# A change to a kernel

A Trainium2 kernel in raw Bass. Each change is traced through the code before it is run; then its result is given, and at the end why.

## The inputs

From the reference program:

~~~python
D_MODEL = 1024
BATCH = 1
SEQ = 512
DEPTH = 1
GRID_W = 64
CTX_LEN = 256
MIX_W = D_MODEL
NA_HEADS = 8
NA_HEAD_DIM = 64
NA_W = NA_HEADS * NA_HEAD_DIM
NA_KH = 8
NA_KW = 16
SGU_GROUPS = 8
SGU_W = MIX_W - NA_W
SGU_GROUP_DIM = SGU_W // SGU_GROUPS
SGU_CHUNK = 128
IN_COLS = 3 * NA_W + 2 * SGU_W
N_GROUPS = 4
EXPERTS_PER_GROUP = 4
N_EXPERTS = N_GROUPS * EXPERTS_PER_GROUP
TOP_K = 2
D_EXPERT = D_MODEL // 2
N_MOD = 6
EPS = 1e-6
DEPTH_2 = 2
D_MIX = D_MODEL
D_CONV = D_MIX // 4
D_LRU = D_MIX // 4
D_ATTN = D_MIX // 2
CONV_KERNEL = 31
LRU_HEADS = 4
LRU_HEAD_DIM = D_LRU // LRU_HEADS
LRU_CONV = 4
LRU_C = 8.0
HEAD_DIM = 64
N_Q_HEADS = D_ATTN // HEAD_DIM
N_KV_HEADS = 2
GQA_REP = N_Q_HEADS // N_KV_HEADS
KV_DIM = N_KV_HEADS * HEAD_DIM
WINDOW = 128
BLOCK = 128
REL_BUCKETS = 32
REL_MAX_DIST = 128
D_FF = 2816
ALPHA = (2.0 * DEPTH_2) ** 0.25
BETA = (8.0 * DEPTH_2) ** -0.25
LN_EPS = 1e-5
D_IN = 2 * D_CONV + 2 * D_LRU + D_ATTN + 2 * KV_DIM
def setup_inputs(seed=0):
    out = dict(first_inputs(seed))
    for name, value in second_inputs(seed + 1).items():
        if name != "x":
            out[name + "_2"] = value
    return out
def setup_inputs(seed=0):
    import zlib
    import numpy as np
    out = dict(_drawn_inputs(seed))
    spreads = {}
    factors = {'q_gain': 8.0,
     'k_gain': 8.0,
     'rpb': 8.0,
     'sgu_ln': 200.0,
     'sgu_b': 200.0,
     'out_gain': 16.587,
     'rg_b': 200.0,
     're_b': 200.0,
     'conv_dw_b_2': 8.0,
     'conv_ln_g_2': 3.138,
     'conv_ln_b_2': 8.0,
     'lru_conv_b_2': 3.857,
     'lru_ba_2': 64.0,
     'lru_bx_2': 31.638,
     'attn_sinks_2': 23.436,
     'rg_w': 2.889,
     're_w': 3.533,
     'w1': 2.746,
     'rel_bias_2': 2.782}
    for name, (base, spread) in spreads.items():
        noise = np.random.default_rng([zlib.crc32(name.encode()), seed]).standard_normal(out[name].shape)
        drawn = base * np.exp(spread * noise) if base else spread * noise
        out[name] = __import__('jax').numpy.asarray(drawn.astype(out[name].dtype))
    for name, factor in factors.items():
        out[name] = (out[name] * factor).astype(out[name].dtype)
    return out
~~~

## The kernel

This version passes the check below. Parts that the changes do not touch are left out, as marked.

~~~python
import concourse.bass as bass
from concourse import mybir
from contextlib import ExitStack
import numpy as np
import math
f32 = mybir.dt.float32
f32r = mybir.dt.float32r
ALU = mybir.AluOpType
ACT = mybir.ActivationFunctionType
AX = mybir.AxisListType
ds = bass.ds
P = 128
SEQ = 512
D = 1024
KC = D // P
TB = SEQ // P
HALF = 512
LAYERS = 2
D_FF = 2816
FC = D_FF // P
# ... lines 21 to 38 left out
CTX = 256
CB_ = CTX // P
EPS = 1e-6
NCOL = 5
NB_ROWS = 8
GRID = 64
# ... lines 45 to 47 left out
WCOLS = 32
# ... lines 49 to 51 left out
W_FROM = [0, 8, 24, 32]
# ... lines 53 to 57 left out
ADA_K = KC // 2
N_FIRST = N_WIN + 8
class Tile:
    def __init__(self, at, pairs=0):
        self.at, self.pairs, self.slot = at, pairs, at % 2
# ... lines 63 to 66 left out
class DistanceRows:
    def __init__(self, nc, room, sem, A, PS):
        self.nc, self.A, self.PS = nc, A, PS
# ... lines 70 to 78 left out
    def stores(self, sp):
        sp.wait_ge(self.ready, 1)
        sp.dma_start(self.rows.rearrange("h (g r) w -> (h g) r w", g=P // QH), self.by_dist.unsqueeze(1).to_broadcast([P, QH, DIST])).then_inc(self.stored, 16)
# ... lines 82 to 85 left out
    def vector(self, dve):
        dve.wait_ge(self.loaded, 48)
        self.nc.vector.tensor_copy(self.wide.rearrange("p (h g) -> p h g", h=QH), self.relb.unsqueeze(2).to_broadcast([32, QH, P // QH])).then_inc(self.widened, 1)
# ... lines 89 to 94 left out
def shared(nc, ctx):
    S = Shared()
    sb = lambda n, shape, dt=f32: ctx.enter_context(nc.sbuf_tensor(n, shape, dt))
    sem = lambda n: ctx.enter_context(nc.semaphore(n))
    S.xtok = sb("xtok", [P, TB, D])
# ... lines 100 to 104 left out
    S.ident = sb("identity", [P, P])
    S.PS = ctx.enter_context(nc.psum_tensor("PS", [P, 8, 512], f32))
# ... lines 107 to 109 left out
def first_block(nc, ctx0, S, A, stop=None):
    xtok, xT_hi, xT_lo, raw, whi, wlo, ident, PS = S.xtok, S.xT_hi, S.xT_lo, S.raw, S.whi, S.wlo, S.ident, S.PS
# ... lines 112 to 114 left out
    def sem(n):
        own_sems.append(nc.alloc_semaphore(n))
        return own_sems[-1]
    def sb(c, n, shape, dt=f32):
        return c.enter_context(nc.sbuf_tensor(n, shape, dt))
    def load_tile(sp, t, src):
        if t.plus(-1) > 0:
            sp.wait_ge(w_lo, t.plus(-1))
        sp.dma_start(raw[:, t.slot, :].rearrange("p (a n) -> p a n", n=src.shape[-1]), src).then_inc(w_loaded[t.slot], 16)
    def split_hi(t):
# ... lines 125 to 127 left out
        nc.scalar.activation(whi[:, t.slot, :], raw[:, t.slot, :], ACT.Copy).then_inc(w_hi, 1)
# ... lines 129 to 136 left out
    XT = (xT_hi, xT_lo)
    ga_row = sb(ctx, "ga_row", [P, D])
    modT = sb(ctx, "modT", [P, 2, KC, 2])
    eps6 = sb(ctx, "eps6", [P, 1])
    ssum = sb(ctx, "sum_of_squares", [P, 8])
    tmp = sb(ctx, "evac_tmp1", [P, 2, SEQ])
    out_gT = sb(ctx, "out_gainT", [P, KC])
    rpad_rows = nc.dram_tensor("rpb_rows", [8, NDR * RP], f32, kind="Internal").ap()
    skewed = nc.dram_tensor("rpb_skewed", [8, (P + 1) * SKEW], f32, kind="Internal").ap()
    v_rows = nc.dram_tensor("v_rows", [SEQ, HALF], f32, kind="Internal").ap()
    ys = nc.dram_tensor("expert_rows", [MAX_BLOCKS * P, D], f32, kind="Internal").ap()
    xs_rows = nc.dram_tensor("slot_rows", [(MAX_BLOCKS + 1) * P, D], f32, kind="Internal").ap()
# ... lines 149 to 157 stand in the diff
    xn = nbt[:, :, :].rearrange("p h n -> p (h n)").rearrange("p (b n) -> p b n", n=D)
    ada = ExitStack()
    wada = sb(ada, "wada", [P, AR, ADA_K, D])
# ... lines 161 to 179 stand in the diff
            sp.dma_start(c2[:, :, :], A["cT"]).then_inc(s_c, 16)
# ... lines 181 to 228 stand in the diff
                    nc.scalar.activation(a_whi[:, p % 4, :], wada[:, i % AR, k, :], ACT.Copy).then_inc(a_hi, 1)
                    if p % KC == 2:
                        rows_out(n - 1)
                    if n == 3 and p % KC >= 4:
                        if p % KC == 4:
# ... lines 234 to 250 stand in the diff
        def _(dve):
            V = nc.vector
            def section_out(n):
                kind, sec, dst = turns[n]
# ... lines 255 to 320 stand in the diff
                    for part in (a_whi, a_wlo):
                        for h in range(2):
                            last = nc.tensor.matmul(PS[0:4, 2 * (n % 2) + h, :], c4[:, kc, :], part[:, p % 4, h * HALF:(h + 1) * HALF], start=kc == 0 and part is a_whi, stop=kc == KC - 1 and part is a_wlo, skip_group_check=True)
# ... lines 324 to 329 stand in the diff
    v_tok = sb(keep, "v_tok", [P, TB + CB_, HALF])
    ug = sb(keep, "u_gelu", [P, TB, HALF])
    vs = sb(keep, "vs_tok", [P, TB, HALF])
    NK = SEQ + CTX
    k_hi = sb(keep, "k_hi1", [P, 8, NK], f32r)
    qk_gain = sb(keep, "qk_gain", [P, 2])
    proj = ExitStack()
    q_tok = sb(proj, "q_tok", [P, TB, HALF])
    k_tok = sb(proj, "k_tok", [P, TB + CB_, HALF])
    sqb = sb(proj, "square_buf", [P, TB, HALF])
    hsum = sb(proj, "head_sums", [P, 3, TB * 8])
    ln_row = sb(proj, "sgu_ln_row", [P, HALF])
    nbm = sb(proj, "nb_mask", [P, 3, WCOLS])
    s_tab, s_vst, s_skew = sem("nb_table"), sem("v_stored"), sem("rows_skewed")
    hcT = ExitStack()
    hc_hi = sb(hcT, "hc_hi", [P, KC, CTX], f32r)
    hc_lo = sb(hcT, "hc_lo", [P, KC, CTX], f32r)
    HC = (hc_hi, hc_lo)
    def chunk(i):
        kc, of_ctx = i % KC, i // KC
        src = PS[:, 4 + kc // 2, kc % 2 * CTX:(kc % 2 + 1) * CTX] if of_ctx else PS[:, kc, :]
        parts = (hc_hi[:, kc, :], hc_lo[:, kc, :]) if of_ctx else (xT_hi[:, kc, :], xT_lo[:, kc, :])
# ... lines 352 to 358 stand in the diff
            nc.scalar.activation(full, src, ACT.Identity, bias=b, scale=s)
        nc.scalar.activation(hi, src, ACT.Identity, bias=b, scale=s).then_inc(hi1, 1)
    def modulate_dve(dve, i):
        src, b, s, (hi, lo), full = chunk(i)
        if i % 2 == 1:
            dve.drain()
        dve.wait_ge(hi1, i + 1)
        if i % 2 == 1:
            nc.vector.tensor_scalar(full, src, s, b, ALU.mult, ALU.add)
            dve.drain()
        nc.vector.tensor_tensor(lo, full, hi.bitcast(f32), ALU.subtract).then_inc(rd1, 1)
    tr1, hi1, rd1, evac1 = sem("h_tr"), sem("h_hi"), sem("h_ready"), sem("proj_evac")
    nv, nr, lnv = sem("head_sq"), sem("head_root"), sem("vs_norm")
    s_ctx, s_row, s_cr, s_nx = sem("ctx_loaded"), sem("proj_rows"), sem("ctx_root"), sem("ctx_normed")
    with nc.Block() as block:
        @block.sync
        def _(sp):
            sp.dma_start(xn[:, TB:, :], A["ctx"][0].rearrange("(b p) d -> p b d", p=P)).then_inc(s_ctx, 16)
            sp.dma_start(ln_row[:, :], A["sgu_ln"][0].partition_broadcast(P)).then_inc(s_row, 16)
            sp.dma_start(qk_gain[:, :], A["qk_gainT"]).then_inc(s_row, 16)
            for n in range(2, N_WIN):
                w_in_tile(sp, n)
# ... lines 381 to 387 stand in the diff
            pool.wait_ge(s_skew, 16 * 8)
            for h in range(8):
                for kind, off in enumerate((0, -8, -16)):
                    skew = bass.AP(skewed.tensor, h * (P + 1) * SKEW + 7 * RP + GRID - 1 + off, [[SKEW, P], [RP, NB_ROWS], [1, WCOLS]])
                    pool.dma_start(nbt[:, h, kind * WIN:(kind + 1) * WIN].rearrange("p (k c) -> p k c", c=WCOLS), skew).then_inc(s_tab, 16)
            pool.wait_ge(evac1, 3)
            pool.dma_start(v_rows.rearrange("(b p) d -> p b d", p=P), v_tok[:, 0:TB, :]).then_inc(s_vst, 16)
            pool.wait_ge(s_tab, 16 * 25)
            for h in range(8):
                t = nbt[:, h, :].rearrange("p (v k c) -> p v k c", v=3, c=WCOLS)
                nc.gpsimd.tensor_tensor(t, t, nbm[:, :, :].unsqueeze(2).to_broadcast([P, 3, NB_ROWS, WCOLS]), ALU.add)
# ... lines 399 to 409 stand in the diff
                t = Tile(n)
                if g == 0:
                    pe.wait_ge(rd1, 2 * kp + 2)
                if n == 2:
                    pe.wait_ge(rd1, KC)
                    pe.wait_ge(s_nx, 1)
                    for kc in range(KC):
                        for b in range(CB_):
                            last = nc.tensor.transpose(PS[:, 4 + kc // 2, (kc % 2 * CB_ + b) * P:(kc % 2 * CB_ + b + 1) * P], xn[:, TB + b, kc * P:(kc + 1) * P], ident[:, :])
                        last.then_inc(tr1, 1)
# ... lines 420 to 424 left out
                src, nb = (XT, TB) if g < NCOL else (HC, CB_)
                for kk in range(2):
                    kc = 2 * kp + kk
                    for b in range(nb):
                        last = product(PS[:, 4 * (g % 2) + b, :], src, (slice(None), kc, slice(b * P, (b + 1) * P)), W, (slice(None), t.slot, slice(kk * HALF, (kk + 1) * HALF)), kc == 0, kc == KC - 1)
                last.then_inc(w_used, 1)
        @block.scalar
        def _(act):
# ... lines 433 to 438 left out
            for b in range(CB_):
                nc.scalar.activation(hc_lo[:, 4 * b:4 * b + 4, :].rearrange("p a n -> p (a n)"), xn[:, TB + b, :], ACT.Square, accum_out=ssum[:, TB + b:TB + b + 1])
            act.drain()
            nc.scalar.activation(ssum[:, TB:TB + CB_], ssum[:, TB:TB + CB_], ACT.Sqrt, bias=eps6[:, 0:1], scale=1.0 / D).then_inc(s_cr, 1)
            dst = [(q_tok[:, :, :], ACT.Copy), (k_tok[:, 0:TB, :], ACT.Copy), (v_tok[:, 0:TB, :], ACT.Copy), (ug[:, :, :], ACT.Gelu_apprx_tanh),
                   (vs[:, :, :], ACT.Gelu_apprx_tanh), (k_tok[:, TB:, :], ACT.Copy), (v_tok[:, TB:, :], ACT.Copy)]
            for g in range(7):
                for kp in range(4):
# ... lines 447 to 452 left out
                    if kp == 2 and g in (1, 2, 6):
# ... lines 454 to 456 left out
                        nc.scalar.activation(hsum[:, r, 0:w], hsum[:, r, 0:w], ACT.Sqrt, bias=eps6[:, 0:1], scale=1.0 / HD).then_inc(nr, 1)
                    if kp == 2 and g == 5:
                        act.wait_ge(lnv, 1)
                        nc.scalar.activation(ssum[:, 0:TB], ssum[:, 0:TB], ACT.Sqrt, bias=eps6[:, 0:1]).then_inc(lnv, 1)
# ... lines 461 to 465 left out
        def _(dve):
# ... lines 467 to 496 left out
            def vs_norm(step):
# ... lines 498 to 501 left out
                if step == 1:
# ... lines 503 to 505 left out
                    V.tensor_copy(ssum[:, 0:TB], sqb[:, 1, 0:2 * TB].rearrange("p (b v) -> p b v", v=2)[:, :, 1]).then_inc(lnv, 1)
# ... lines 507 to 552 left out
    with nc.Block() as block:
        @block.sync
        def _(sp):
            sp.dma_start(wsT[:, :, :], A["sgu_wT"]).then_inc(s_w, 16)
            sp.dma_start(bsT[:, :], A["sgu_bT"]).then_inc(s_w, 16)
            for b in range(TB):
                for j in range(2):
                    src = bass.AP(v_rows.tensor, (4 * j * GRID + W_FROM[b]) * HALF, [[GRID * HALF, 4], [HALF, WCOLS], [1, HALF]])
                    sp.dma_start(v_win[b][:, j * HALF:(j + 1) * HALF], src).then_inc(s_vw, 16)
# ... lines 562 to 584 left out
        def _(act):
# ... lines 586 to 604 left out
            nc.scalar.activation(ssum[:, 0:TB], ssum[:, 0:TB], ACT.Sqrt, bias=eps6[:, 0:1], scale=1.0 / HALF).then_inc(sgr, 1)
# ... lines 606 to 657 left out
    with nc.Block() as block:
# ... lines 659 to 662 left out
        def _(sp):
            S.distance_rows.loads(sp)
            sp.wait_ge(s_z, 1)
            sp.dma_start(ys[MIN_BLOCKS * P:, :].rearrange("(j p) d -> p j d", p=P),
                         vs[:, 0:2, :].rearrange("p a n -> p (a n)").unsqueeze(1).to_broadcast([P, MAX_BLOCKS - MIN_BLOCKS, D])).then_inc(s_zd, 16)
# ... lines 668 to 715 left out
        def _(act):
# ... lines 717 to 722 left out
            for u in range(PAIRS_):
# ... lines 724 to 728 left out
                nc.scalar.activation(pT[:, u % 2, 0, :, :].rearrange("p j q -> p (j q)"), PS[:, 4, :], ACT.Copy).then_inc(a_pt, 1)
        @block.vector
        def _(dve):
# ... lines 732 to 753 left out
            def finish(u):
                h = u // 2
                dve.wait_ge(a_o, u + 1)
                at = u % 2 * 2
                V.tensor_tensor(ona[:, at:at + 2, h * HD:(h + 1) * HD], PS[:, 6 + u % 2, 0:2 * P].rearrange("p (b d) -> p b d", d=P)[:, :, h % 2 * HD:(h % 2 + 1) * HD],
                                dn[:, u % 4, :].unsqueeze(2).to_broadcast([P, 2, HD]), ALU.mult).then_inc(a_oo, 1)
# ... lines 760 to 769 left out
    s_n, s_rows, s_sum = sem("mrg_norm"), sem("mrg_rows_out"), sem("mrg_rows_summed")
    MERGE_ORDER = [4, 5, 6, 7, 0, 1, 2, 3]
    s_z2, s_xsz = sem("zeros_set_again"), sem("slots_cleared")
    with nc.Block() as block:
        @block.gpsimd
        def _(pool):
            nc.gpsimd.memset(sqb[:, 0:2, :], 0.0).then_inc(s_z2, 1)
            pool.wait_ge(s_z2, 1)
            pool.dma_start(xs_rows.rearrange("(j p) d -> p j d", p=P),
                           sqb[:, 0:2, :].rearrange("p a n -> p (a n)").unsqueeze(1).to_broadcast([P, MAX_BLOCKS + 1, D])).then_inc(s_xsz, 16)
            pool.wait_ge(s_xsz, 16)
        @block.sync
        def _(sp):
            for n in range(2, 8):
                w_out_tile(sp, n)
            for k, row in enumerate((1, 0)):
                sp.wait_ge(w_lo, N_WIN + 7 + k)
                sp.dma_start(raw[:, k, :], late_rows[row, :].partition_broadcast(P)).then_inc(s_late_in, 16)
            sp.wait_ge(s_late_in, 32)
        @block.scalar
        def _(act):
            def turn(i):
# ... lines 792 to 797 left out
                nc.scalar.activation(xT_hi[:, kc, :], PS[:, 4 + i % 4, :], ACT.Copy, scale=out_gT[:, kc:kc + 1]).then_inc(hi5, 1)
# ... lines 799 to 807 left out
            nc.scalar.activation(ssum[:, 0:TB], ssum[:, 0:TB], ACT.Sqrt, bias=eps6[:, 0:1], scale=1.0 / HALF).then_inc(s_sr, 1)
# ... lines 809 to 819 left out
        def _(dve):
# ... lines 821 to 858 left out
            for b in range(TB):
                dve.wait_ge(s_rows, b + 1)
                residual(b, 1)
        @block.tensor
        def _(pe):
            def transposes(i):
                kc = MERGE_ORDER[i]
                src = ug if kc >= 4 else ona
# ... lines 867 to 872 left out
            for n in range(8):
# ... lines 874 to 878 left out
                for b in range(TB):
# ... lines 880 to 882 left out
                    if n == 7:
                        last.then_inc(s_rows, 1)
# ... lines 885 to 912 left out
    def load_up(sp, s, e, n):
        src = A["w1" if n < 4 else "w3"][0, e, n % 4 * 2 * P:(n % 4 + 1) * 2 * P, :].rearrange("a (p k) n -> p (a k) n", p=P)
        sp.dma_start(e_raw(s).rearrange("p (a n) -> p a n", n=D_EXP), src).then_inc(e_ld[s % RAW], 16)
    def load_down(sp, s, e, k):
        src = A["w2"][0, e, k * P:(k + 1) * P, :].rearrange("a (k p) n -> p (a k) n", p=P)
        sp.dma_start(e_raw(s).rearrange("p (a n) -> p a n", n=D), src).then_inc(e_ld[s % RAW], 16)
# ... lines 919 to 929 left out
    class At:
        def __init__(self, j, n, back=0, turns=None):
# ... lines 932 to 934 left out
            turns = turns if turns is not None else 0 if self.first else j - (1 + back)
# ... lines 936 to 940 left out
        near, last = [engine.value_load(plan[0:1, at:at + 1], min_val=EXPERTS - 2, max_val=MAX_BLOCKS) for at in (26, 25)]
# ... lines 942 to 958 left out
    lower = sb(rt, "before", [P, P])
# ... lines 960 to 977 left out
    with nc.Block() as block:
        @block.sync
        def _(sp):
            for d, n in ((rw[:, :, :], "router_w"), (lower[:, :], "before"), (first4[:, :], "first4"), (jrow[:, :], "jrow")):
                sp.dma_start(d, A[n]).then_inc(q_ld, 16)
            sp.dma_start(rbT[0:4, :], A["rg_b"][0].unsqueeze(1)).then_inc(q_ld, 16)
            sp.dma_start(rbT[4:20, :], A["re_b"][0].rearrange("g e -> (g e)").unsqueeze(1)).then_inc(q_ld, 16)
# ... lines 985 to 991 left out
            sp.dma_start(gf_row[:, :], late_rows[2, :].partition_broadcast(P)).then_inc(gf_loaded, 16)
# ... lines 993 to 1002 left out
        def _(act):
            def expert_hi(n):
                t = At(0, n)
                act.wait_ge(e_ld[t.slot % RAW], t.loads)
                nc.scalar.activation(e_whi(t.slot), e_raw(t.slot), ACT.Copy).then_inc(e_hi, 1)
            for kc in range(0, KC, 2):
                act.wait_ge(q_tr, kc + 1)
                nc.scalar.activation(hfT[:, kc, :], PS[:, kc, :], ACT.Copy).then_inc(q_ev, 1)
            for b in range(TB):
                act.wait_ge(q_n, b + 1)
                nc.scalar.activation(hf_hi[:, b, :], hf[:, b, :], ACT.Copy).then_inc(q_hh, 1)
# ... lines 1014 to 1022 left out
            for h in range(2):
                act.wait_ge(q_in, h + 1)
                nc.scalar.activation(xs_tok[:, h * HALF:(h + 1) * HALF], PS[:, 6 + h, :], ACT.Copy).then_inc(q_xs, 1)
# ... lines 1026 to 1055 left out
        def _(dve):
# ... lines 1057 to 1114 left out
            TT(r80[:, 4, 0:TB, :], of_group(lg)[:, :, 0:4], by_set(top_1)[:, :, 0:1].to_broadcast([P, TB, 4]), ALU.subtract).then_inc(q_e1, 1)
# ... lines 1116 to 1151 left out
            TT(in_first[:, :, :], jrow[:, :].unsqueeze(1).to_broadcast([P, TB, P]), r1[:, 0, :].unsqueeze(2).to_broadcast([P, TB, P]), ALU.is_equal).then_inc(q_slots, 1)
# ... lines 1153 to 1188 left out
    with nc.Block() as block:
# ... lines 1190 to 1281 left out
        def _(act):
            def store(n, done):
                act.wait_ge(e_used, done)
                act.wait_ge(e_st, 16 * n)
                nc.scalar.activation(yb[:, :], PS[:, 6:8, :].rearrange("p a n -> p (a n)"), ACT.Copy).then_inc(e_y, 1)
                act.wait_ge(e_y, n + 1)
                act.dma_start(ys[ds(n * P - P, P), :], yb[:, :]).then_inc(e_st, 16)
            def hi(t):
# ... lines 1290 to 1292 left out
                nc.scalar.activation(e_whi(t.slot), e_raw(t.slot), ACT.Copy).then_inc(e_hi, 1)
            def rows_hi(n):
                act.wait_ge(e_xt, n)
                nc.scalar.activation(xs_hi[:, :, :].rearrange("p k n -> p (k n)"), PS[:, 0:2, :].rearrange("p a n -> p (a n)"), ACT.Copy).then_inc(e_xh, 1)
            def hidden_hi(n):
                act.wait_ge(e_tr, n)
                nc.scalar.activation(hT_hi[:, :, :].rearrange("p k n -> p (k n)"), PS[:, 4, :], ACT.Copy).then_inc(e_hh, 1)
# ... lines 1300 to 1303 left out
            for h in range(2):
                act.wait_ge(*((e_half, 1) if h == 0 else (e_xt, 1)))
                nc.scalar.activation(xs_hi[:, 4 * h:4 * h + 4, :].rearrange("p k n -> p (k n)"), PS[:, h, :], ACT.Copy).then_inc(e_xh if h else e_half_hi, 1)
# ... lines 1307 to 1386 left out
    s_first = sem("first_scaled")
    s_ga = [sem(f"y_rows{b}") for b in range(TB)]
    with nc.Block() as block:
# ... lines 1390 to 1396 left out
        def _(dve):
            V = nc.vector
            for b in range(TB):
                dve.wait_ge(s_first, b + 1)
# ... lines 1401 to 1406 left out
        def _(act):
            for b in range(TB):
                act.wait_ge(s_ga[b], 32)
                nc.scalar.activation(yA[:, b, :], yA[:, b, :], ACT.Copy, scale=gates[:, 0, b:b + 1]).then_inc(s_first, 1)
# ... lines 1411 to 1420 left out
CUT = SEQ // 2
# ... lines 1422 to 1429 left out
def second_block(nc, ctx, S, A, out):
    xtok, xT_hi, xT_lo, ident, PS = S.xtok, S.xT_hi, S.xT_lo, S.ident, S.PS
    whi, wlo = S.whi, S.wlo
    def sem(n):
        return ctx.enter_context(nc.semaphore(n))
    def sb(c, n, shape, dt=f32):
        return c.enter_context(nc.sbuf_tensor(n, shape, dt))
# ... lines 1437 to 1441 left out
    def load_tile(sp, t, src):
        if t.n >= 4:
            sp.wait_ge(w_lo, t.room)
        sp.dma_start(raw[t.n % 4].rearrange("p (a n) -> p a n", n=src.shape[-1]), src).then_inc(w_loaded[t.n % 4], 16)
    def split_hi(t):
# ... lines 1447 to 1449 left out
        nc.scalar.activation(t.hi, raw[t.n % 4], ACT.Copy).then_inc(w_hi, 1)
# ... lines 1451 to 1457 left out
    XT = (xT_hi, xT_lo)
# ... lines 1459 to 1478 left out
    def ffn_tile(s, k, h=None, turns=0):
# ... lines 1480 to 1482 left out
        if k < 2 * UP_HEAD:
            at = FC - 12 + 2 * (k - 2)
# ... lines 1485 to 1487 left out
        if k < 64:
            at = 2 * (k - 60)
# ... lines 1490 to 1535 left out
    def norm_rows(sp, s):
        if s:
            sp.wait_ge(ln_done, 2 * s)
        sp.dma_start(g_row[:, :], A["ln_g_2"][s // 3, s % 3, :].partition_broadcast(P)).then_inc(rows_loaded, 16)
        sp.dma_start(b_row[:, :], A["ln_b_2"][s // 3, s % 3, :].partition_broadcast(P)).then_inc(rows_loaded, 16)
    def sums(b, h):
        at = xtok[:, b, h * HALF:(h + 1) * HALF]
# ... lines 1543 to 1558 left out
    def ln_finish_dve(dve, s, half, rows_done=None):
        at = slice(2 * half, 2 * half + 2)
# ... lines 1561 to 1577 left out
        for kc in (0, 4, 1, 5, 2, 6, 3, 7):
# ... lines 1579 to 1581 left out
    def turn_act(act, s, half, kc):
        src, cols = turned(half, kc)
# ... lines 1584 to 1587 left out
        nc.scalar.activation(xT_hi[:, kc, cols], src, ACT.Copy).then_inc(xT_hi_ready, 1)
    def turn_dve(dve, s, half, kc):
        src, cols = turned(half, kc)
        n = (2 * s + half) * KC
        dve.wait_ge(xT_hi_ready, n + kc + 1)
        nc.vector.tensor_tensor(xT_lo[:, kc, cols], src, xT_hi[:, kc, cols].bitcast(f32), ALU.subtract).then_inc(xT_ready, 1)
# ... lines 1594 to 1600 left out
    def ffn(s):
# ... lines 1602 to 1604 left out
        with ExitStack() as c:
# ... lines 1606 to 1624 left out
            with nc.Block() as block:
                @block.sync
                def _(sp):
# ... lines 1628 to 1639 left out
                    if final:
                        rows = out[0].rearrange("(b p) d -> p b d", p=P)
                        for b in range(TB):
                            sp.wait_ge(rows_final, b + 1)
                            sp.dma_start(rows[:, b, :], xtok[:, b, :]).then_inc(stored, 16)
                        sp.wait_ge(stored, 16 * TB)
                @block.scalar
                def _(act):
                    def unit(w):
# ... lines 1649 to 1653 left out
                        nc.scalar.activation(h_hi[:, ds(w.i, 1), w.cols], hsum[:, w.two:w.two + 1, 0:w.width], ACT.Copy).then_inc(f["h_hi_ready"], 1)
# ... lines 1655 to 1815 left out
    def mixer(s):
# ... lines 1817 to 1820 left out
        with ExitStack() as c:
# ... lines 1822 to 1856 left out
            def diag(k, ch):
                at = (2 * k + ch) % 8
# ... lines 1859 to 1868 left out
            with nc.Block() as block:
                @block.sync
                def _(sp):
                    sp.dma_start(small[:, :, 0:42], A["mix_small_2"][l]).then_inc(m["small_loaded"], 16)
                    sp.dma_start(sink_l[:, :], A["attn_sinks_2"][l, :].partition_broadcast(P)).then_inc(m["small_loaded"], 16)
# ... lines 1874 to 1877 left out
                    for ch in range(2):
                        for hh in range(2):
                            for dst, src in ((gate_a, "lru_wa_2"), (gate_x, "lru_wx_2")):
                                sp.dma_start(dst[hh * HD:(hh + 1) * HD, ch, hh * HD:(hh + 1) * HD], A[src][l, 2 * ch + hh]).then_inc(m["gates_loaded"], 16)
# ... lines 1882 to 1989 left out
                def _(dve):
# ... lines 1991 to 2003 left out
                    def gated(half):
                        at = slice(half * CUT, (half + 1) * CUT)
# ... lines 2006 to 2009 left out
                    def tap(k, half=None):
                        at = slice(0, SEQ) if half is None else slice(half * CUT, (half + 1) * CUT)
# ... lines 2012 to 2089 left out
            with nc.Block() as block:
# ... lines 2091 to 2101 left out
                def _(pe):
                    def scores(u):
                        p, at = u % 2, 2 * (u % 2)
# ... lines 2105 to 2158 left out
                def _(act):
# ... lines 2160 to 2168 left out
                    for u in range(QH + 1):
# ... lines 2170 to 2176 left out
                        if u >= 1:
# ... lines 2178 to 2180 left out
                            nc.scalar.activation(pT[:, (u - 1) % 2, 1, :, :], PS[:, 5, :].rearrange("k (b q) -> k b q", q=P), ACT.Copy).then_inc(m["pt_out1"], 1)
# ... lines 2182 to 2187 left out
                        if u == 6:
                            act.wait_ge(m["scan_out"], l + 1)
                            nc.scalar.activation(xT_hi[:, 2:4, :], xc[:, :, :], ACT.Copy).then_inc(m["y_hi"], 1)
# ... lines 2191 to 2193 left out
                def _(dve):
# ... lines 2195 to 2217 left out
                    def normalised(u):
                        dve.wait_ge(m["o_done"], U + u + 1)
                        h = u // 2 + 4 * (u % 2)
                        V.tensor_tensor(o_tok[:, :, h * HD:(h + 1) * HD], PS[:, 6 + u % 2, :].rearrange("q (b d) -> q b d", d=P)[:, :, u % 2 * HD:(u % 2 + 1) * HD],
                                        dsum[:, u % 4, :].unsqueeze(2).to_broadcast([P, TB, HD]), ALU.mult).then_inc(m["o_out"], 1)
# ... lines 2223 to 2259 left out
            with nc.Block() as block:
# ... lines 2261 to 2266 left out
                def _(act):
                    for kc in range(4):
                        act.wait_ge(m["otr_done"], l * 4 + kc + 1)
                        nc.scalar.activation(xT_hi[:, 4 + kc, :], PS[:, kc, :], ACT.Copy).then_inc(m["y_hi"], 1)
# ... lines 2271 to 2275 left out
                    nc.scalar.activation(xT_hi[:, 0:2, :], sq[:, :, :], ACT.Copy).then_inc(m["silu_out"], 1)
# ... lines 2277 to 2320 left out
                def _(pe):
# ... lines 2322 to 2325 left out
                    def out_rows(n, blocks, start, stop):
# ... lines 2327 to 2335 left out
                        for b in blocks:
                            for kk in range(2):
                                last = product(PS[:, (0 if half else 4) + b, :], XT, (slice(None), 2 * kp + kk, slice(b * P, (b + 1) * P)), (t.hi, t.lo), (slice(None), slice(kk * HALF, (kk + 1) * HALF)),
# ... lines 2339 to 2356 left out
def constants():
    i = np.arange(P)
    at = np.arange(3 * P)
    distance = np.maximum(2 * P - 1 - at, 0)
    exact = REL_BUCKETS // 2
    large = exact + (np.log(np.maximum(distance, 1).astype(np.float32) / exact) / math.log(REL_MAX_DIST / exact) * (REL_BUCKETS - exact)).astype(np.int32)
    bucket = np.where(distance < exact, distance, np.minimum(large, REL_BUCKETS - 1))
    back = 2 * P - 1 - at
    kcol = np.arange(WCOLS)[None, :]
    starts = [(np.clip(QCOLS * b + np.arange(P) % QCOLS - KW // 2, 0, GRID - KW)[:, None], W_FROM[b]) for b in (0, 1, 3)]
    wide = lambda row: np.ascontiguousarray(np.broadcast_to(row.astype(np.float32), (P, row.size)))
    return {
        "ident": np.eye(P, dtype=np.float32),
# ... lines 2370 to 2376 stand in the diff
    }
PAIRS = [h for c in range(4) for h in (c, c + 4)]
def laid_out(inputs):
    g = lambda n: np.asarray(inputs[n])
    c = np.ascontiguousarray
    A = {n: g(n) for n in (
        "x", "ctx", "w_ada", "b_ada", "w_in", "rpb", "sgu_ln", "w_out", "rg_b", "re_b", "w1", "w3", "w2", "ffn_w_gate_2", "ffn_w_up_2",
        "ffn_w_down_2", "ln_g_2", "ln_b_2", "lru_wa_2", "lru_wx_2", "w_out_2")}
    A["cT"] = c(np.stack([g("c")[0], g("c_ctx")], 0).reshape(2, KC, P).transpose(2, 1, 0))
    A["b_adaT"] = c(g("b_ada")[0].reshape(6, KC, P).transpose(2, 0, 1))
    A["out_gainT"] = c(g("out_gain")[0].reshape(KC, P).T)
    A["qk_gainT"] = c(np.stack([np.tile(g("q_gain")[0], 2), np.tile(g("k_gain")[0], 2)], 1))
    A["sgu_wT"] = c(g("sgu_w")[0].transpose(2, 0, 1))
    A["sgu_bT"] = c(g("sgu_b")[0].T)
    A["router_w"] = c(np.concatenate([g("rg_w")[0], g("re_w")[0].transpose(1, 0, 2).reshape(D, EXPERTS)], 1).reshape(KC, P, GROUPS + EXPERTS).transpose(1, 0, 2))
    A["lnT_2"] = c(np.stack([g("ln_g_2"), g("ln_b_2")], 2).reshape(LAYERS, 3, 2, KC, P).transpose(0, 4, 1, 2, 3))
    w = g("w_in_2")
    wq = w[:, :, 1024:1536].reshape(LAYERS, D, QH, HD)[:, :, PAIRS].reshape(LAYERS, D, QH * HD)
    A["w_in_2"] = c(np.concatenate([w[:, :, :1024], wq, w[:, :, 1536:]], 2))
# ... lines 2396 to 2399 left out
    A["mix_small_2"] = c(np.concatenate(rows, 1).reshape(LAYERS, 42, 2, P).transpose(0, 3, 2, 1))
    A.update(constants())
    return A
def build(nc, A, out):
    with ExitStack() as ctx:
        S = shared(nc, ctx)
        first_block(nc, ctx, S, A)
        second_block(nc, ctx, S, A, out)
def kernel(**inputs):
# ... lines 2409 to 2411 left out
    arrays, A = {}, {}
    for name, a in laid_out(inputs).items():
        arrays["in_" + name] = a
        A[name] = nc.dram_tensor("in_" + name, a.shape, mybir.dt.from_np(a.dtype), kind="ExternalInput").ap()
# ... lines 2416 to 2418 left out
~~~

## The check

Each version is built for the chip and then run in the instruction-level simulator with its race detector on. The run must end, and the outputs must be finite and agree with the reference within bounds. A version can fail by a data race, a semaphore race, a deadlock, NaN or inf, wrong values, a read of memory that it has not written, or a refusal by the build. The simulator fills memory that was never written with NaN and refuses most reads of bytes that still belong to an earlier tile. The race detector takes semaphore waits and drains, with what follows from them, as order. Queue order serves between TensorE's matmuls and transposes, except in the row-tile case below; on another engine it does not order a compute instruction's write after an earlier compute instruction's read, whatever the distance. It also counts as data races, when nothing orders them, two engines on one PSUM bank and 32-partition quadrant, reads included; two matmuls from different row tiles of one tiling mode into one bank and quadrant; and two Pool instructions in which different Q7 cores both read or both write the same 16 partitions, the cores being counted from each operand's start partition. A wait on an engine's compute instruction covers its earlier compute instructions. Most reads of SBUF or PSUM bytes last written under another tensor's name are refused, padding included.

## Change 1, to the kernel above

~~~diff
--- before.py
+++ after.py
@@ -149,9 +149,9 @@
     s_in, s_c, s_cb, s_scb = sem("x_loaded"), sem("c_loaded"), sem("c_silu"), sem("c_bcast")
     AR = 4
     s_aw = [sem(f"ada_w{k}") for k in range(AR)]
-    s_brow, s_x = sem("ada_bias_rows"), sem("x_in")
+    s_brow, s_x = [sem(f"ada_bias_row{k}") for k in range(2)], sem("x_in")
     s_cl, a_hi, a_lo, a_used, s_first = sem("c_parts"), sem("ada_hi"), sem("ada_lo"), sem("ada_used"), sem("ada_first_tiles")
-    s_rows, s_wide, s_out, s_bias = sem("ada_rows"), sem("ada_spread"), sem("ada_out"), sem("ada_bias")
+    s_rows, s_wide, s_out, s_xn = sem("ada_rows"), sem("ada_spread"), sem("ada_out"), sem("x_normed")
     s_rt, s_rpb, s_rpr, s_rps = sem("ssum_root"), sem("rpb_in"), sem("rpb_rows_sem"), sem("rpb_pad")
     under = ctx.enter_context(ExitStack())
     nbt = sb(under, "nb_bias", [P, 8, 3 * WIN])
@@ -161,19 +161,20 @@
     sc2 = sb(ada, "silu_c", [P, KC, 2])
     c2 = sb(ada, "c_in", [P, KC, 2])
     c4 = sb(ada, "silu_c_parts", [P, KC, 4], f32r)
-    b_adaT = sb(ada, "b_adaT", [P, 6, KC])
     rpad = sb(ada, "rpb_padded", [8 * NDR, RP])
-    cond_sum = sb(ada, "cond_sum", [4, P + 2])
+    cond_sum = sb(ada, "cond_sum", [5, P + 2])
     shf_new, scf_new, gf_new = [sb(ada, n, [P, D]) for n in ("shf_new", "scf_new", "gf_new")]
     late_rows = nc.dram_tensor("late_rows", [3, D], f32, kind="Internal").ap()
     s_late, s_late_out = sem("late_rows_ready"), sem("late_rows_stored")
-    four_rows = sb(ada, "four_rows", [4, 2, D])
+    five_rows = sb(ada, "five_rows", [5, 2, D])
     a_whi, a_wlo = (t[:, :, :].rearrange("p k n -> p (k n)").rearrange("p (s n) -> p s n", n=D) for t in (xT_hi, xT_lo))
     w_in_cols = [0, 1, 2, 3, 4, 1, 2]
     def w_in_tile(sp, n):
         load_tile(sp, Tile(n), A["w_in"][0, n % 4 * 2 * P:(n % 4 + 1) * 2 * P, w_in_cols[n // 4] * HALF:(w_in_cols[n // 4] + 1) * HALF].rearrange("(k p) n -> p k n", p=P))
     turns = [("f", 0, 0), ("f", 1, 1), ("r", 3, shf_new), ("r", 4, scf_new), ("r", 5, gf_new), ("r", 2, ga_row)]
-    pieces = lambda n: range(KC * (n - 1), KC * n)
+    WHOLE = 2
+    pieces = lambda n: range(KC * (n - WHOLE), KC * (n - WHOLE + 1))
+    EARLY, LATE = (0, 1, 4, 5), (2, 3, 6, 7)
     with nc.Block() as block:
         @block.sync
         def _(sp):
@@ -181,48 +182,53 @@
             for n, (_, sec, _) in enumerate(turns):
                 for h in range(2):
                     i = 2 * n + h
-                    if i == 2:
-                        for _, bsec, row in turns[2:]:
-                            sp.dma_start(row[:, :], A["b_ada"][0, bsec * D:(bsec + 1) * D].partition_broadcast(P)).then_inc(s_brow, 16)
-                    if i == 4:
+                    if i == 6:
                         sp.dma_start(xtok[:, :, :], A["x"][0].rearrange("(b p) d -> p b d", p=P)).then_inc(s_x, 16)
                     if i >= AR:
-                        if i - AR < 2:
+                        if i - AR < 2 * WHOLE:
                             sp.wait_ge(s_first, i - AR + 1)
                         else:
-                            sp.wait_ge(a_lo, ADA_K * (i - AR - 1))
+                            sp.wait_ge(a_lo, ADA_K * (i - AR - 2 * WHOLE + 1))
                     sp.dma_start(wada[:, i % AR, :, :], A["w_ada"][0, h * ADA_K * P:(h + 1) * ADA_K * P, sec * D:(sec + 1) * D].rearrange("(k p) n -> p k n", p=P)).then_inc(s_aw[i % AR], 16)
             for n in range(2):
                 w_in_tile(sp, n)
         @block.gpsimd
         def _(pool):
             nc.gpsimd.memset(rpad[:, :], 0.0)
+            nc.gpsimd.memset(five_rows[:, :, :], 0.0)
             nc.gpsimd.memset(eps6[:, :], EPS)
             pool.drain().then_inc(s_rps, 1)
         @block.scalar
         def _(act):
+            def bias_row(n):
+                sec = turns[n][1]
+                act.dma_start(five_rows[4:5, n % 2, :], A["b_ada"][0:1, sec * D:(sec + 1) * D]).then_inc(s_brow[n % 2], 16)
             def rows_out(n):
+                if n >= WHOLE:
+                    act.wait_ge(a_used, KC * (n - WHOLE + 1))
+                else:
+                    act.wait_ge(s_first, 2 * n + 2)
                 if n:
-                    act.wait_ge(a_used, KC * n)
-                else:
-                    act.wait_ge(s_first, 2)
-                if n >= 2:
-                    act.wait_ge(s_wide, n - 1)
-                m = 4 if n else 2
-                nc.scalar.activation(four_rows[0:m, n % 2, :], PS[0:m, 2 * (n % 2):2 * (n % 2) + 2, :].rearrange("p a n -> p (a n)"), ACT.Copy).then_inc(s_rows, 1)
+                    act.wait_ge(s_wide, n)
+                    if n + 1 < len(turns):
+                        bias_row(n + 1)
+                m = 4 if n >= WHOLE else 2
+                nc.scalar.activation(five_rows[0:m, n % 2, :], PS[0:m, 2 * (n % 2):2 * (n % 2) + 2, :].rearrange("p a n -> p (a n)"), ACT.Copy).then_inc(s_rows, 1)
             act.dma_start(ident[:, :], A["ident"]).then_inc(s_in, 16)
             act.dma_start(out_gT[:, :], A["out_gainT"]).then_inc(s_x, 16)
             act.dma_start(cond_sum[:, :], A["cond_sum"]).then_inc(s_in, 16)
             act.wait_ge(s_c, 16)
             nc.scalar.activation(sc2[:, :, :], c2[:, :, :], ACT.Silu).then_inc(s_cb, 1)
-            act.dma_start(b_adaT[:, :, :], A["b_adaT"]).then_inc(s_bias, 16)
             act.drain()
             nc.scalar.activation(c4[:, :, 0:2], sc2[:, :, :], ACT.Copy).then_inc(s_cl, 1)
             act.wait_ge(s_rps, 1)
             act.dma_start(rpad[:, 48:79], A["rpb"][0].rearrange("h r w -> (h r) w")).then_inc(s_rpb, 16)
-            for n in range(1, len(turns)):
+            bias_row(0)
+            bias_row(1)
+            rows_out(0)
+            for n in range(WHOLE, len(turns)):
                 for p in pieces(n):
-                    i, k = 2 + p // ADA_K, p % ADA_K
+                    i, k = 2 * WHOLE + p // ADA_K, p % ADA_K
                     act.wait_ge(s_aw[i % AR], 16 * (i // AR + 1))
                     if p >= 4:
                         act.wait_ge(a_used, p - 3)
@@ -234,17 +240,19 @@
                             act.wait_ge(s_x, 32)
                         b = p % KC - 4
                         nc.scalar.activation((whi, wlo)[b // 2][:, b % 2, :], xtok[:, b, :], ACT.Square, accum_out=ssum[:, b:b + 1])
-                    if n == 4 and p % KC == 4:
+                    if n == 4 and p % KC == 0:
                         act.drain()
                         nc.scalar.activation(ssum[:, 0:TB], ssum[:, 0:TB], ACT.Sqrt, bias=eps6[:, 0:1], scale=1.0 / D).then_inc(s_rt, 1)
-                    if n == 5 and p % KC == 4:
                         act.wait_ge(s_rpb, 16)
                         act.dma_start(rpad_rows.rearrange("h (r w) -> (h r) w", w=RP), rpad[:, :]).then_inc(s_rpr, 16)
-                    if n == 5 and p % KC == 6:
-                        act.wait_ge(s_late, 1)
-                        for k, row in enumerate((shf_new, scf_new, gf_new)):
-                            act.dma_start(late_rows[k:k + 1, :], row[0:1, :]).then_inc(s_late_out, 16)
+                    if n == 4 and p % KC >= 4:
+                        b = p % KC - 4
+                        act.wait_ge(s_rt, 2)
+                        nc.scalar.activation(xn[:, b, :], xtok[:, b, :], ACT.Copy, scale=ssum[:, b:b + 1]).then_inc(s_xn, 1)
             rows_out(len(turns) - 1)
+            act.wait_ge(s_late, 1)
+            for k, row in enumerate((shf_new, scf_new, gf_new)):
+                act.dma_start(late_rows[k:k + 1, :], row[0:1, :]).then_inc(s_late_out, 16)
             act.wait_ge(s_late_out, 48)
             act.wait_ge(s_rpr, 16)
         @block.vector
@@ -255,66 +263,58 @@
                 dve.wait_ge(s_wide, n + 1)
                 at = 4 + 2 * (n % 2)
                 if kind == "f":
-                    if n == 0:
-                        dve.wait_ge(s_bias, 16)
-                    last = V.tensor_tensor(modT[:, n, :, :], PS[:, at, 0:2 * KC].rearrange("p (c v) -> p c v", v=2), b_adaT[:, n, :].unsqueeze(2).to_broadcast([P, KC, 2]), ALU.add)
-                    if n == 1:
-                        dve.drain()
-                        V.tensor_scalar(modT[:, 1, :, :], modT[:, 1, :, :], 1.0, None, ALU.add)
+                    src = PS[:, at, 0:2 * KC].rearrange("p (c v) -> p c v", v=2)
+                    last = V.tensor_scalar(modT[:, n, :, :], src, float(n), None, ALU.add)
                 else:
-                    if n == 2:
-                        dve.wait_ge(s_brow, 64)
-                    last = V.tensor_tensor(dst[:, :], PS[:, at:at + 2, :].rearrange("p a n -> p (a n)"), dst[:, :], ALU.add)
-                    if sec == 4:
-                        dve.drain()
-                        V.tensor_scalar(scf_new[:, :], scf_new[:, :], 1.0, None, ALU.add)
+                    src = PS[:, at:at + 2, :].rearrange("p a n -> p (a n)")
+                    last = V.tensor_scalar(dst[:, :], src, 1.0 if sec == 4 else 0.0, None, ALU.add)
                 last.then_inc(s_out, 1)
                 if sec == 5:
                     dve.drain().then_inc(s_late, 1)
             dve.wait_ge(s_cl, 1)
             V.tensor_tensor(c4[:, :, 2:4], sc2[:, :, :], c4[:, :, 0:2].bitcast(f32), ALU.subtract).then_inc(s_scb, 1)
-            for n in range(1, len(turns)):
+            section_out(0)
+            for n in range(WHOLE, len(turns)):
                 for p in pieces(n):
-                    i, k = 2 + p // ADA_K, p % ADA_K
+                    i, k = 2 * WHOLE + p // ADA_K, p % ADA_K
                     dve.wait_ge(a_hi, p + 1)
                     V.tensor_tensor(a_wlo[:, p % 4, :], wada[:, i % AR, k, :], a_whi[:, p % 4, :].bitcast(f32), ALU.subtract).then_inc(a_lo, 1)
                     if p % KC == 5:
                         section_out(n - 1)
-                    if n == 5 and p % KC == 1:
+                    if n == 4 and p % KC == 1:
                         dve.wait_ge(s_rt, 1)
-                        V.reciprocal(ssum[:, 0:TB], ssum[:, 0:TB])
-                        dve.drain()
-                    if n == 5 and p % KC in (2, 3, 4, 6):
-                        b = (2, 3, 4, 6).index(p % KC)
-                        V.tensor_scalar(xn[:, b, :], xtok[:, b, :], ssum[:, b:b + 1], None, ALU.mult)
+                        V.reciprocal(ssum[:, 0:TB], ssum[:, 0:TB]).then_inc(s_rt, 1)
             section_out(len(turns) - 1)
         @block.tensor
         def _(pe):
             def spread(n):
                 kind = turns[n][0]
                 pe.wait_ge(s_rows, n + 1)
+                pe.wait_ge(s_brow[n % 2], 16 * (n // 2 + 1))
                 if n >= 2:
                     pe.wait_ge(s_out, n - 1)
                 at = 4 + 2 * (n % 2)
-                m = 4 if n else 2
                 if kind == "f":
                     for c in range(KC):
-                        last = nc.tensor.matmul(PS[:, at, 2 * c:2 * c + 2], four_rows[0:m, n % 2, c * P:(c + 1) * P], cond_sum[0:m, P:P + 2], start=True, stop=True)
+                        last = nc.tensor.matmul(PS[:, at, 2 * c:2 * c + 2], five_rows[:, n % 2, c * P:(c + 1) * P], cond_sum[:, P:P + 2], start=True, stop=True)
                 else:
                     for h in range(2):
-                        last = nc.tensor.matmul(PS[:, at + h, :], cond_sum[:, 0:P], four_rows[:, n % 2, h * HALF:(h + 1) * HALF], start=True, stop=True)
+                        last = nc.tensor.matmul(PS[:, at + h, :], cond_sum[:, 0:P], five_rows[:, n % 2, h * HALF:(h + 1) * HALF], start=True, stop=True)
                 last.then_inc(s_wide, 1)
             pe.wait_ge(s_cb, 1)
-            for i in range(2):
-                pe.wait_ge(s_aw[i], 16)
-                for k in range(ADA_K):
-                    kc = ADA_K * i + k
-                    for h in range(2):
-                        last = nc.tensor.matmul(PS[0:2, h, :], sc2[:, kc, :], wada[:, i, k, h * HALF:(h + 1) * HALF], start=kc == 0, stop=kc == KC - 1, skip_group_check=True)
-                last.then_inc(s_first, 1)
-            pe.wait_ge(s_in, 32)
+            for n in range(WHOLE):
+                for i in (2 * n, 2 * n + 1):
+                    pe.wait_ge(s_aw[i], 16)
+                    for k in range(ADA_K):
+                        kc = ADA_K * (i % 2) + k
+                        for h in range(2):
+                            last = nc.tensor.matmul(PS[0:2, 2 * n + h, :], sc2[:, kc, :], wada[:, i, k, h * HALF:(h + 1) * HALF], start=kc == 0, stop=kc == KC - 1, skip_group_check=True)
+                    last.then_inc(s_first, 1)
+                    if i == 2:
+                        pe.wait_ge(s_in, 32)
+                        spread(0)
             pe.wait_ge(s_scb, 1)
-            for n in range(1, len(turns)):
+            for n in range(WHOLE, len(turns)):
                 for p in pieces(n):
                     kc = p % KC
                     pe.wait_ge(a_lo, p + 1)
@@ -324,6 +324,12 @@
                     last.then_inc(a_used, 1)
                     if kc == 3:
                         spread(n - 1)
+                    if n == 5 and kc in (5, 6):
+                        pe.wait_ge(s_xn, TB)
+                        pe.wait_ge(s_out, n)
+                        for c in EARLY[2 * (kc - 5):2 * (kc - 5) + 2]:
+                            for b in range(TB):
+                                nc.tensor.transpose(PS[:, c, b * P:(b + 1) * P], xn[:, b, c * P:(c + 1) * P], ident[:, :])
             spread(len(turns) - 1)
     ada.close()
     keep = ctx.enter_context(ExitStack())
@@ -352,7 +358,8 @@
         return src, modT[:, 0, kc, of_ctx:of_ctx + 1], modT[:, 1, kc, of_ctx:of_ctx + 1], parts, tmp[:, kc % 2, 0:src.shape[-1]]
     def modulate_act(act, i):
         src, b, s, (hi, _), full = chunk(i)
-        act.wait_ge(tr1, i + 1 if i < KC else i // 2 * 2 + 2)
+        if i not in EARLY:
+            act.wait_ge(tr1, LATE.index(i) + 1 if i < KC else i // 2 * 2 + 2 - len(EARLY))
         if i % 2 == 0:
             if i >= 2:
                 act.wait_ge(rd1, i - 1)
@@ -381,7 +388,7 @@
         @block.gpsimd
         def _(pool):
             pool.dma_start(nbm[:, :], A["nb_mask"]).then_inc(s_tab, 16)
-            pool.wait_ge(tr1, 2 * KC)
+            pool.wait_ge(tr1, 2 * KC - len(EARLY))
             for h in range(8):
                 each = bass.AP(rpad_rows.tensor, h * NDR * RP, [[0, NB_ROWS], [0, QCOLS], [1, NDR * RP]])
                 pool.dma_start(bass.AP(skewed.tensor, h * (P + 1) * SKEW, [[QCOLS * SKEW + RP, NB_ROWS], [SKEW + 1, QCOLS], [1, NDR * RP]]), each).then_inc(s_skew, 16)
@@ -399,11 +406,10 @@
             pool.wait_ge(s_vst, 16)
         @block.tensor
         def _(pe):
-            for b in range(TB):
-                for kc in range(KC):
+            for kc in LATE:
+                for b in range(TB):
                     last = nc.tensor.transpose(PS[:, kc, b * P:(b + 1) * P], xn[:, b, kc * P:(kc + 1) * P], ident[:, :])
-                    if b == TB - 1:
-                        last.then_inc(tr1, 1)
+                last.then_inc(tr1, 1)
             pe.wait_ge(rd1, 4)
             for n in range(N_WIN):
                 g, kp = n // 4, n % 4
@@ -2370,7 +2376,7 @@
         "before": (i[:, None] < i[None, :]).astype(np.float32),
         "first4": wide(np.array([4, 3, 2, 1])),
         "jrow": wide(np.arange(P)),
-        "cond_sum": np.concatenate([np.repeat([[1.0], [0], [1], [0]], P, 1), np.tile(np.eye(2), (2, 1))], 1).astype(np.float32),
+        "cond_sum": np.concatenate([np.repeat([[1.0], [0], [1], [0], [1]], P, 1), [[1, 0], [0, 1], [0, 0], [0, 0], [1, 1]]], 1).astype(np.float32),
         "nb_mask": np.ascontiguousarray(np.stack([np.where((kcol + f >= start) & (kcol + f < start + KW), 0, NEG) for start, f in starts], 1).astype(np.float32)),
         "distance_mask": np.ascontiguousarray(np.broadcast_to(np.where((back >= 0) & (back < P), 0, NEG).astype(np.float32), (P, DIST))),
         "bucket_hot": (bucket[None, :] == np.arange(REL_BUCKETS)[:, None]).astype(np.float32),
~~~

### Trace

1. The diff, in order:
   - Semaphores: `s_brow` becomes two, `s_bias` goes, `s_xn` arrives.
   - Buffers: `b_adaT` goes. `cond_sum` and `four_rows` grow to 5 partitions (`five_rows`). `pieces` is now offset by `WHOLE = 2`. `EARLY`/`LATE` are new.
   - SP: the broadcast bias loads go, `xtok` loads at i=6, and the `wada` slot waits are re-indexed.
   - Pool: a memset of `five_rows`.
   - ACT: `bias_row`, a new `rows_out`, the root moved to n=4, `xn` written by ACT, and the late-row stores moved after `rows_out(5)`.
   - DVE: `section_out` by `tensor_scalar`, the reciprocal at n=4, no `xn` writes.
   - PE: two whole sections in banks 0-3, `spread(0)` after i=2, and early transposes into banks 0,1,4,5.
   - Next block: `tr1` counts and the `LATE` loop.
   - Constants: `cond_sum`.

2. `wada` slots. Tiles i=0..3 are issued with no wait. For i=4..7, `s_first` must reach 1..4; PE raises it once per tile after `s_aw[i]` reaches 16. For i=8, `a_lo >= 4*(8-4-4+1)` = 4, the last piece of tile 4 (p=0..3, `i = 4 + p//4`). For i=11 the wait is 16, covering p=12..15 of tile 7. The last piece is p=31, tile 11, and ACT waits `s_aw[3] >= 48`. No two loads are in flight on one `s_aw`.

3. Who writes `five_rows`? Pool memsets all 5 rows, drains and raises `s_rps`. ACT waits `s_rps` before `bias_row(0)` and `bias_row(1)`, so each row-4 DMA follows the memset. `rows_out(0)` and `rows_out(1)` write rows 0:2 only; rows 2,3 stay zero in both slots. PE reaches the zeros through `s_rows`. The three memsets start at partition 0, so each Q7 core keeps its own partitions.

4. Slot reuse. `rows_out(n)` for n>=1 waits `s_wide >= n`, so spread(n-1) is complete before `bias_row(n+1)` fills slot (n+1)%2, the slot that spread read. ACT's rows 0:m into slot n%2 need spread(n-2), which is earlier still. The waits on `s_brow[n%2]` are 16, 32, 48 for n=0,2,4 and the same for n=1,3,5. Each next DMA comes after the spread that waited for the last, so no wait can be met by a mix of increments.

5. Values. Spread of kind "f" uses `[[1,0],[0,1],[0,0],[0,0],[1,1]]`: row 0 or row 1, plus bias. Kind "r" uses 1,0,1,0,1: the hi and lo parts of c, plus bias. `float(n)` adds 0 for section 0 and 1 for section 1; section 4 adds 1.0 and the rest 0. These are the old sums. The constant's shape is (5,130), matching `[5, P + 2]`, and the operands start at partition 0.

6. Can the engines lock? PE: i=0,1,2, then spread(0) needs `s_rows >= 1`. ACT runs `rows_out(0)` before its loop, needing `s_first >= 2`. DVE's `section_out(0)` needs `s_wide >= 1`. At p=2 ACT's `rows_out(1)` needs `s_first >= 4` and `s_wide >= 1`, both from PE before its loop. PE p=3 runs spread(1) with `s_rows >= 2`, and DVE p=5 then gets `s_wide >= 2`. Middle: ACT p=10 needs `a_used >= 8` and `s_wide >= 2`; p=7 was fed already. Last: `rows_out(5)` needs 32 and 5. The late wait on `s_late` needs `section_out(4)` at DVE p=29, which needs spread(4) at PE p=27. All progress.

7. Accumulator banks. n=2 starts in banks 0,1, read by `rows_out(0)`; spread(0) waited `s_rows >= 1` earlier on PE. n=3 starts in 2,3 after spread(1) waited `s_rows >= 2`. n=4 and n=5 follow spread(2) and spread(3) likewise. spread(0) falls inside the open group of banks 2,3, but it writes bank 4. The Trainium skill's PSUM page says a first matmul clears bits only over its own bank and quadrants, so the open sums survive.

8. Normalisation. Squares finish at p=15. At p=16 ACT drains and takes the root in place, `s_rt`=1. DVE at p=17 waits 1, inverts and raises 2. ACT at p=20..23 waits 2 and writes `xn`. Only ACT can raise the first count, since DVE's increment follows its wait. DVE p=17 depends on `a_hi >= 18`, issued before ACT's wait. `xtok` was waited by ACT at p=12 through `s_x >= 32`. `xn` is a view of `nbt` with no earlier reader.

9. Early transposes, the riskiest place. Could they meet a reader or another group? At n=5, kc=5 they write banks 0,1; kc=6 writes 4,5. Banks 0,1 held n=4, read by `rows_out(4)`; spread(4), at kc=3, waited `s_rows >= 5`. Banks 4,5 held spread(4), read by `section_out(4)`; `pe.wait_ge(s_out, n)` with n=5 demands that fifth section. DVE reaches it after p=29, whose `a_lo` PE already took. Bank 4's change from a 5-row matmul to a 128-row transpose is ordered through that same semaphore too. `ident` was covered by `s_in >= 32`; `xn` by `s_xn >= 4`.

10. Across the block boundary, `modulate_act(0)` reads bank 0 with no `tr1` wait. The transposes precede PE's spread(5), whose `s_wide` DVE waits on in the same block, so they are complete before that block ends. The old DVE writes of `xn` crossed the same boundary to PE.

11. `tr1` counts: LATE gives 1..4 for kc 2,3,6,7, and i=2,3,6,7 wait for exactly those. Context adds 8: i=8 waits 10-4=6, being 4 plus two chunks; i=15 waits 16-4=12. Pool waits 12 before refilling `nbt`. While ACT reads banks 0,1,4,5, PE writes 2,3,6,7. `rd1 >= 4` still precedes projections into banks 0-3.

12. Late rows: `s_late` comes from a DVE drain after section 5, by which `shf_new`, `scf_new` and `gf_new` are all written. The stores are waited at 48. Space shrinks by `b_adaT`; one semaphore is added. Readers of `tr1` in unprinted lines cannot be checked.

13. Weighing: no printed line leaves an access open. The riskiest new access is the transposes into banks 4,5 while DVE may still read section 4, closed by `pe.wait_ge(s_out, n)`; next is the unwaited read of bank 0, closed by the block's end. The forecast is a pass, with the remaining doubt on lines left out.

Verdict before the run: it passes the check (chance of passing: 87 in 100).

### Result

The version passed the check.

## Why change 1 passed

A near version failed with a semaphore race:

~~~text
SemaphoreRace: PE (I-347) waits for semaphore $113 ada_bias_rows >= 16, which can be met by Activation (I-93) (incremented it to 16) and also by Activation (I-94) (incremented it to 32): on hardware the wait may pass after either.
~~~

From that version to this one:

~~~diff
--- before.py
+++ after.py
@@ -150,5 +150,5 @@
     AR = 4
     s_aw = [sem(f"ada_w{k}") for k in range(AR)]
-    s_brow, s_x = sem("ada_bias_rows"), sem("x_in")
+    s_brow, s_x = [sem(f"ada_bias_row{k}") for k in range(2)], sem("x_in")
     s_cl, a_hi, a_lo, a_used, s_first = sem("c_parts"), sem("ada_hi"), sem("ada_lo"), sem("ada_used"), sem("ada_first_tiles")
     s_rows, s_wide, s_out, s_xn = sem("ada_rows"), sem("ada_spread"), sem("ada_out"), sem("x_normed")
@@ -203,5 +203,5 @@
             def bias_row(n):
                 sec = turns[n][1]
-                act.dma_start(five_rows[4:5, n % 2, :], A["b_ada"][0:1, sec * D:(sec + 1) * D]).then_inc(s_brow, 16)
+                act.dma_start(five_rows[4:5, n % 2, :], A["b_ada"][0:1, sec * D:(sec + 1) * D]).then_inc(s_brow[n % 2], 16)
             def rows_out(n):
                 if n >= WHOLE:
@@ -291,5 +291,5 @@
                 kind = turns[n][0]
                 pe.wait_ge(s_rows, n + 1)
-                pe.wait_ge(s_brow, 16 * (n + 1))
+                pe.wait_ge(s_brow[n % 2], 16 * (n // 2 + 1))
                 if n >= 2:
                     pe.wait_ge(s_out, n - 1)
~~~

The change replaces SP's broadcast loads of the `b_ada` rows, and ACT's load of `b_adaT` for the first two sections, by row 4 of `five_rows`, one small DMA per section issued by ACT. `bias_row(0)` and `bias_row(1)` are issued back to back with no wait between them, so two DMAs are in flight together.

In the near version both raised one semaphore, and `spread(0)` waited `s_brow >= 16`. The message names that wait on `ada_bias_rows`: I-93 or I-94 can be the one that meets it. The two are likely the first two `bias_row` DMAs. Had row 1's arrived first, `spread(0)` could have read row 4 of slot 0 before its bias landed.

Here `then_inc(s_brow[n % 2], 16)` gives each slot its own count, and PE waits `s_brow[n % 2] >= 16 * (n // 2 + 1)`. Within a slot the next DMA cannot overlap: `bias_row(n + 1)` follows `act.wait_ge(s_wide, n)`, and spread(n-1), which raises `s_wide` to n, had itself waited for that slot's previous DMA.

The rule comes from the message. The Trainium skill's DMA page supports it: two DMAs in flight that share a semaphore can fill each other's count, so where a wait counts only one of them, each in-flight slot needs its own.

The early transposes are held by `s_xn >= TB` and `s_out >= n`.

The trace in hindsight. The forecast was right. Step 4 decided it: it gave the waits as 16, 32, 48 per slot and tied each next DMA to the spread that had waited for the last, which is the point where the near version failed. Step 9 closes the early transposes: with n=5, `s_out >= 5` needs `section_out(4)`, issued at p=29, and `s_rows >= 5` at kc=3 covers banks 0 and 1. Steps 2, 6 and 11 recount correctly: 4 for tile 8, 16 for tile 11, `tr1` 6 at i=8 and 12 at i=15. Step 1 has one slip: the root was already at n=4, and it moved from `p % KC == 4` to `p % KC == 0`; step 8 traces the new place correctly. Step 12 left readers of `tr1` in unprinted lines open; the pass settles that for this check. No chip run is shown.

To carry over. When bulk loads on one semaphore become per-slot DMAs issued ahead, check that no two DMAs in flight raise the same semaphore while a wait needs only the first, and that a slot's next DMA follows a wait on the consumer of its previous one.
